# A change to a kernel

A Trainium2 kernel in Tile. Each change is traced through the code before it is run; then its result is given, and at the end why.

## The inputs

From the reference program:

~~~python
D_MODEL = 1024
BATCH = 1
SEQ = 512
DEPTH = 2
GRID_W = 64
N_HEADS = 16
HEAD_DIM = D_MODEL // N_HEADS
NA_ROWS = 8
NA_COLS = 16
NA_QCOLS = NA_COLS
NA_KCOLS = 2 * NA_COLS
GQA_KV_HEADS = 4
GQA_GROUP = N_HEADS // GQA_KV_HEADS
Q_BLOCK = 128
ROPE_THETA = 10000.0
ROPE_PAIRS = HEAD_DIM // 4
N_GROUPS = 4
EXPERTS_PER_GROUP = 8
N_EXPERTS = N_GROUPS * EXPERTS_PER_GROUP
TOP_K = 2
D_EXPERT = D_MODEL // 2
MOE_BLOCK = 128
N_MIXERS = 2
N_NA_LAYERS = (DEPTH + 1) // 2
N_GQA_LAYERS = DEPTH // 2
DEEPNORM_ALPHA = (2 * DEPTH) ** 0.25
DEEPNORM_BETA = (8 * DEPTH) ** -0.25
ADA_INIT = 0.2
LN_EPS = 1e-5
RMS_EPS = 1e-6
kernel_name = "hybrid_natten_gqa_hmoe_deepnorm"
_drawn_inputs = setup_inputs
def setup_inputs(seed: int = 0) -> dict:
    key = jax.random.key(seed)
    ks = jax.random.split(key, 20)
    f32 = jnp.float32
    D = D_MODEL
    inv = D ** -0.5
    kvd = GQA_KV_HEADS * HEAD_DIM
    def nrm(k, shape, scale):
        return jax.random.normal(k, shape, f32) * scale
    na_cols = jnp.concatenate([jnp.ones((2 * D,), f32), jnp.full((D,), DEEPNORM_BETA, f32)])
    gqa_cols = jnp.concatenate([jnp.ones((D + kvd,), f32), jnp.full((kvd,), DEEPNORM_BETA, f32)])
    return {
        "x": nrm(ks[0], (BATCH, SEQ, D), 1.0),
        "c": nrm(ks[1], (BATCH, D), 1.0),
        "ada_w": nrm(ks[2], (DEPTH, D, 6 * D), ADA_INIT * inv),
        "ada_b": nrm(ks[3], (DEPTH, 6 * D), 0.01),
        "ln_g": 1.0 + nrm(ks[4], (DEPTH, 2, D), 0.01),
        "ln_b": nrm(ks[5], (DEPTH, 2, D), 0.01),
        "na_w_qkv": nrm(ks[6], (N_NA_LAYERS, D, 3 * D), inv) * na_cols,
        "na_rpb": nrm(ks[7], (N_NA_LAYERS, N_HEADS, 2 * NA_ROWS - 1, 2 * NA_COLS - 1), 0.1),
        "na_w_o": nrm(ks[8], (N_NA_LAYERS, D, D), inv * DEEPNORM_BETA),
        "gqa_w_qkv": nrm(ks[9], (N_GQA_LAYERS, D, D + 2 * kvd), inv) * gqa_cols,
        "gqa_q_norm": 1.0 + nrm(ks[10], (N_GQA_LAYERS, HEAD_DIM), 0.01),
        "gqa_k_norm": 1.0 + nrm(ks[11], (N_GQA_LAYERS, HEAD_DIM), 0.01),
        "gqa_w_o": nrm(ks[12], (N_GQA_LAYERS, D, D), inv * DEEPNORM_BETA),
        "moe_w_group": nrm(ks[13], (DEPTH, D, N_GROUPS), inv),
        "moe_b_group": nrm(ks[14], (DEPTH, N_GROUPS), 0.01),
        "moe_w_expert": nrm(ks[15], (DEPTH, D, N_EXPERTS), inv),
        "moe_b_expert": nrm(ks[16], (DEPTH, N_EXPERTS), 0.01),
        "moe_w_gate": nrm(ks[17], (DEPTH, N_EXPERTS, D, D_EXPERT), inv),
        "moe_w_up": nrm(ks[18], (DEPTH, N_EXPERTS, D, D_EXPERT), inv),
        "moe_w_down": nrm(ks[19], (DEPTH, N_EXPERTS, D_EXPERT, D), (D_EXPERT ** -0.5) * DEEPNORM_BETA),
    }
def setup_inputs(seed=0):
    import zlib
    import numpy as np
    out = dict(_drawn_inputs(seed))
    spreads = {}
    factors = {'ada_b': 3.914,
     'na_rpb': 8.0,
     'gqa_q_norm': 26.347,
     'gqa_k_norm': 27.419,
     'moe_b_group': 6.971,
     'moe_b_expert': 6.032}
    for name, (base, spread) in spreads.items():
        noise = np.random.default_rng([zlib.crc32(name.encode()), seed]).standard_normal(out[name].shape)
        drawn = base * np.exp(spread * noise) if base else spread * noise
        out[name] = __import__('jax').numpy.asarray(drawn.astype(out[name].dtype))
    for name, factor in factors.items():
        out[name] = (out[name] * factor).astype(out[name].dtype)
    return out
~~~

## The kernel

This version passes the check below. Parts that the changes do not touch are left out, as marked.

~~~python
import numpy as np
from contextlib import ExitStack
import concourse.bass as bass
import concourse.tile as tile
from concourse import mybir
from concourse.bass import ds
F32 = mybir.dt.float32
F32R = mybir.dt.float32r
BF16 = mybir.dt.bfloat16
I32 = mybir.dt.int32
AF = mybir.ActivationFunctionType
OP = mybir.AluOpType
AX = mybir.AxisListType
PSUM = bass.MemoryType.PSUM
P = 128
D = 1024
S = 512
NT = S // P
KD = D // P
H = 16
HD = 64
E = 32
F = 512
CAP = 64
NITEM = 16
DEPTH = 2
ALPHA = (2 * DEPTH) ** 0.25
LN_EPS = 1e-5
RMS_EPS = 1e-6
BIG = 1.0e30
# ... lines 31 to 36 stand in the diff
    def __init__(self, ctx, tc, a, out, dbg=None):
# ... lines 38 to 43 stand in the diff
        self.held = [0, 0]
    def dump(self, name, ap):
        if name in self.dbg:
# ... lines 47 to 67 stand in the diff
                    add(("kv", c), a["wkv1"][c])
                for c in range(4):
                    add(("q1", c), a["wq1"][c])
            for h in range(2):
# ... lines 72 to 78 stand in the diff
                        for i in range(2):
                            add(("gu", l, 2 * j + i, n, kh), a["gu"][l, 2 * j + i, n, kh])
                for fh in range(2):
                    for i in range(2):
                        add(("dn", l, 2 * j + i, fh), a["dn"][l, 2 * j + i, fh])
            self.wend = getattr(self, "wend", []) + [len(wl)]
    def open_x(self, pool, l, n):
        self.wx, self.size = (pool, self.wend[l]), [NWB, n]
    def close_x(self):
        self.wx, self.size = None, [NWB, 0]
    def W(self, key):
        i = self.wpos[key]
        if key in self.wt:
# ... lines 92 to 101 stand in the diff
            self.held[n] += self.wi != i
            self.wi += 1
        return self.wt.pop(key)[0]
    def rstd(self, pool, v, n, eps, extra, tag, out=None):
        nc = self.nc
        t = pool.tile([P, n], F32, name=tag + "t", bufs=2)
        nc.vector.tensor_scalar(t, v, eps, None, op0=OP.add)
        r = pool.tile([P, n], F32, name=tag + "r", bufs=2)
        nc.scalar.activation(r, t, AF.Ln)
        nc.scalar.activation(r, r, AF.Exp, scale=-0.5)
# ... lines 112 to 118 left out
        out = r if out is None else out
        nc.vector.tensor_tensor(out, r, u, op=OP.mult)
        return out
    def mm(self, out, l, r, start, stop, **kw):
        self.nc.tensor.matmul(out, l, r, start=start, stop=stop, **kw)
    def tr(self, out, in_):
        self.nc.tensor.transpose(out, in_, self.ident)
    def act_table(self, name):
        self.tc.keep_in_program_order(self.nc.scalar.preload_act_table_set(name))
    def split(self, pool, src, shape, bufs):
        nc = self.nc
        h = pool.tile(list(shape), F32R, name="wh", bufs=bufs)
        lo = pool.tile(list(shape), F32R, name="wl", bufs=bufs)
        nc.scalar.activation(h, src, AF.Copy)
        nc.gpsimd.tensor_tensor(lo, src, h.bitcast(F32), op=OP.subtract)
# ... lines 134 to 140 stand in the diff
        self.close_x()
        def const(name, shape, pool=cst):
            t = pool.tile(list(shape), F32, name="c_" + name)
            nc.gpsimd.dma_start(t, a[name])
            return t
# ... lines 146 to 154 stand in the diff
        self.lnc = const("lnc", [P, DEPTH, 4, KD])
        self.mod = [cst.tile([P, F], F32, name=f"mod{l}") for l in range(DEPTH)]
        self.col = [cst.tile([P, 4, KD], F32, name=f"col{l}") for l in range(DEPTH)]
        self.late = False
        self.act_table("natural_log_exp_and_others")
        self.csil = cst.tile([P, KD], F32, name="csil")
        nc.scalar.activation(self.csil, self.cT, AF.Exp, scale=-1.0)
        nc.vector.tensor_scalar(self.csil, self.csil, 1.0, None, op0=OP.add)
        nc.vector.reciprocal(self.csil, self.csil)
        nc.vector.tensor_tensor(self.csil, self.cT, self.csil, op=OP.mult)
        self.cst = cst
        for l in range(DEPTH):
            self.layer(l)
    def late_consts(self):
        nc, a, cst = self.nc, self.a, self.cst
        self.iota64 = self.const("iota64", [P, CAP])
        self.iom = self.const("iom", [P, E])
        self.rb = [cst.tile([P, 36], F32, name=f"rb{l}") for l in range(DEPTH)]
        self.wr = [self.const(f"wr{l}", [P, KD, 36]) for l in range(DEPTH)]
        for l in range(DEPTH):
            nc.gpsimd.dma_start(self.rb[l], bcast(a[f"rb{l}"], [P, 36]))
        self.tri = cst.tile([P, P], BF16, name="trib")
# ... lines 177 to 179 left out
        self.ones = cst.tile([P, P], BF16, name="ones")
        nc.gpsimd.memset(self.ones, 1.0)
    def ada_cols(self, pool, mod, dst, js, tag):
        nc = self.nc
        pc = pool.tile([P, 4, NR], F32, name=tag)
        for i in range(4):
            self.mm(pc[:, i, :], mod[:, 128 * i:128 * i + 128], self.indc, True, True)
        for n, j, one in js:
            nc.vector.tensor_scalar(dst[:, n].rearrange("p (j i) -> p j i", j=2),
                                    pc[:, :, j:j + 2].rearrange("p i j -> p j i"), one, None, op0=OP.add)
    def row(self, ps, l, j):
# ... lines 191 to 197 stand in the diff
                s = self.csil[:, 4 * h + k:4 * h + k + 1]
                if h == 0 and k == 0:
# ... lines 200 to 208 stand in the diff
        g1 = pool.tile([P, D], F32, name="kd", bufs=1)
        for h in range(2):
            ps = pp.tile([P, F], F32, name="pj")
            self.row(ps, l, 4 + h)
            nc.vector.tensor_scalar(g1[:, 512 * h:512 * h + 512], ps, 1.0, None, op0=OP.add)
        for h in range(2):
            for kh in range(2):
                z = self.W(("wo", l, h, kh)).rearrange("p (k n) -> p k n", k=4)
                w[h, kh] = z
                nc.gpsimd.tensor_tensor(z, z, bcast(g1[:, None, 512 * h:512 * h + 512], [P, 4, F]), op=OP.mult)
        return w
    def fold_cols(self, out_s, out_b, g, b, sc, sh):
        nc = self.nc
# ... lines 222 to 238 stand in the diff
        V = qv.tile([P, NT, D], F32, name="V")
        V6 = qv.tile([P, NT - 1, D], F32, name="V6")
        QK = {(n, i): qv.tile([P, S], F32, name=f"qk{n}_{i}") for i in range(8) for n in range(2)}
        with tc.tile_pool(reuse_waits="tile", name="m0", bufs=1) as pool, tc.tile_pool(reuse_waits="tile", name="m0p", bufs=5, space=PSUM) as pp:
            Z = pool.tile([P, KD, 64], F32, name="Z")
            nc.gpsimd.memset(Z, 0.0)
            nc.vector.tensor_copy(Z[:, :, 32], self.csil)
            self.Zo = self.cst.tile([P, 64], F32, name="Zo")
            nc.gpsimd.memset(self.Zo, 0.0)
            nc.gpsimd.memset(self.Zo[:, 32:33], 1.0)
# ... lines 249 to 291 stand in the diff
                    for i in range(2):
                        wh, wl = self.split(pool, w[:, :, 128 * i:128 * i + 128], [P, 1024], 4)
                        wh, wl = (z.rearrange("p (k n) -> p k n", k=KD) for z in (wh, wl))
                        ps = pp.tile([P, S], F32, name="pj")
                        for k in range(KD):
                            self.mm(ps, wh[:, k], hH[:, k, :], k == 0, False)
                            self.mm(ps, wh[:, k], hL[:, k, :], False, False)
                            self.mm(ps, wl[:, k], hH[:, k, :], False, k == KD - 1)
                        q = QK[n, 2 * c + i]
                        if n == 0:
# ... lines 302 to 308 stand in the diff
            k0 = (0, 64, 192, 256)[b]
            ty = (0, 1, 1, 2)[b]
            po = rz = None
            for i in range(8):
                bi = pool.tile([P, 2, 256], F32, name="bias", bufs=3)
                nc.scalar.dma_start(bi, a["nab"][i, ty])
                if i % 4 == 0:
                    po = pp.tile([P, 4, P], F32, name="po", bufs=1)
                    rz = pool.tile([P, 4, 2], F32, name="rz", bufs=3)
                pr = pool.tile([P, 2, 256], F32, name="pr", bufs=4)
                s = pool.tile([P, 1, 2], F32, name="st", bufs=6)
                pss = [pp.tile([P, 256], F32, name="ps", bufs=3) for _ in range(2)]
                for h in range(2):
                    r = slice(64 * h, 64 * h + 64)
                    self.mm(pss[h], QK[0, i][r, 128 * b:128 * b + 128], QK[1, i][r, k0:k0 + 256], True, True)
                for h in range(2):
                    nc.vector.tensor_tensor_reduce(out=pr[:, h, :], in0=pss[h], in1=bi[:, h, :], scale=-1.0,
                                                   scalar=3.0e38, op0=OP.add, op1=OP.min, accum_out=s[:, 0, h:h + 1])
                for h in range(2):
                    nc.scalar.activation(pr[:, h, :], pr[:, h, :], AF.Exp, bias=s[:, 0, h:h + 1], scale=-1.0,
                                         accum_out=rz[:, i % 4, h:h + 1])
                pt = pp.tile([P, 2, 2, P], F32, name="pt")
                for h in range(2):
                    for kt in range(2):
                        self.tr(pt[:, h, kt, :], pr[:, h, 128 * kt:128 * kt + 128])
                t = pool.tile([P, 2, 2, P], F32, name="pts", bufs=3)
                nc.scalar.activation(t, pt, AF.Copy)
                for kt in range(2):
                    for h in range(2):
                        hs = slice(128 * i + 64 * h, 128 * i + 64 * h + 64)
                        vv = (V[:, kt, hs], V6[:, kt, hs], V6[:, 1 + kt, hs], V[:, 2 + kt, hs])[b]
                        self.mm(po[64 * h:64 * h + 64, i % 4, :], vv, t[:, h, kt, :], kt == 0, kt == 1)
# ... lines 341 to 343 left out
    def mixer1(self, st):
        nc, a, tc = self.nc, self.a, self.tc
        qv = st.enter_context(tc.tile_pool(reuse_waits="tile", name="qv1", bufs=1))
        kHL = [qv.tile([P, 4, S], F32R, name=n) for n in ("kHH", "kLL")]
        V = qv.tile([P, NT, 256], F32, name="V")
        qS = [qv.tile([P, NT, 4, P], F32R, name=f"qS{c}") for c in range(4)]
        with tc.tile_pool(reuse_waits="tile", name="m1", bufs=1) as pool, tc.tile_pool(reuse_waits="tile", name="m1p", bufs=3, space=PSUM) as pp:
            rt = pool.tile([P, 4, NT, HD], F32, name="rt")
            nc.gpsimd.dma_start(rt[:, 0:2], a["rope"])
            gn = pool.tile([P, 4, HD], F32, name="gn")
            for i in range(4):
                nc.gpsimd.dma_start(gn[:, i, :], bcast(a["gain"][i:i + 1], [P, HD]))
            for i in (2, 3, 0, 1):
                nc.gpsimd.tensor_tensor(rt[:, i], rt[:, i % 2], bcast(gn[:, i:i + 1, :], [P, NT, HD]), op=OP.mult)
            hH = pool.tile([P, KD, S], F32R, name="hTH")
# ... lines 359 to 365 stand in the diff
                for t in range(NT):
                    ts = slice(128 * t, 128 * t + 128)
                    ps = pp.tile([P, 4, HD], F32, name="pj")
                    po = ps.rearrange("p h d -> p (h d)")
                    for k in range(KD):
                        c = slice(256 * (k % 4), 256 * (k % 4) + 256)
                        wh, wl = hl[k // 4]
                        self.mm(po, hH[:, k, ts], wh[:, c], k == 0, False)
                        self.mm(po, hH[:, k, ts], wl[:, c], False, False)
                        self.mm(po, hL[:, k, ts], wh[:, c], False, k == KD - 1)
                    yield t, ps
            def rope(ps, t, which, ss):
                sq = pool.tile([P, 4, HD], F32, name="sq", bufs=1)
                nc.scalar.activation(sq, ps, AF.Square)
                nc.vector.tensor_reduce(ss[:, t, :], sq, axis=AX.X, op=OP.add)
                t1 = pool.tile([P, 4, HD], F32, name="t1", bufs=2)
                t2 = pool.tile([P, 4, HD], F32, name="t2", bufs=2)
                nc.vector.tensor_tensor(t1, ps, bcast(rt[:, 2 * which, t:t + 1, :], [P, 4, HD]), op=OP.mult)
# ... lines 384 to 386 left out
                for f in range(2):
                    nc.vector.tensor_tensor(tv[:, :, :, f, :], pv[:, :, :, 1 - f, :],
                                            bcast(sv[:, None, :, f, :], [P, 4, 2, 16]), op=OP.mult)
# ... lines 390 to 396 left out
            kk = {}
            for t, ps in proj(("kv", 0)):
                t1, t2 = rope(ps, t, 1, ss)
                kk[t] = pool.tile([P, 4, HD], F32, name="kk", bufs=4)
                nc.vector.tensor_tensor(kk[t], t1, t2, op=OP.add)
            r = root(ss, 1.0)
            for t in range(NT):
                nc.vector.tensor_tensor(kk[t], kk[t], bcast(r[:, t, :, None], [P, 4, HD]), op=OP.mult)
                kd = pool.tile([P, 2, 4, 2, HD], F32R, name="kd", bufs=1)
                for d in range(2):
                    nc.scalar.activation(kd[:, 0, :, d, :], kk[t], AF.Copy)
                nc.vector.tensor_tensor(kd[:, 1, :, 0, :], kk[t], kd[:, 0, :, 0, :].bitcast(F32), op=OP.subtract)
                nc.gpsimd.tensor_tensor(kd[:, 1, :, 1, :], kk[t], kd[:, 0, :, 1, :].bitcast(F32), op=OP.subtract)
                for n in range(2):
                    pt = pp.tile([P, 4, P], F32, name="pt")
                    for h in range(4):
                        self.tr(pt[:, h, :], kd[:, n, h].bitcast(F32))
                    if n:
                        nc.vector.tensor_copy(kHL[n][:, :, 128 * t:128 * t + 128], pt)
                    else:
                        nc.scalar.activation(kHL[n][:, :, 128 * t:128 * t + 128], pt, AF.Copy)
            for t, ps in proj(("kv", 1)):
                nc.scalar.activation(V[:, t, :], ps, AF.Copy)
            for c in range(4):
                ss = pool.tile([P, NT, 4], F32, name="ss", bufs=2)
                qq = {}
                for t, ps in proj(("q1", c)):
                    t1, t2 = rope(ps, t, 0, ss)
                    qq[t] = pool.tile([P, 4, HD], F32, name="kk", bufs=4)
                    nc.gpsimd.tensor_tensor(qq[t], t1, t2, op=OP.add)
                r = root(ss, HD ** -0.5)
                for t in range(NT):
                    nc.vector.tensor_tensor(qq[t], qq[t], bcast(r[:, t, :, None], [P, 4, HD]), op=OP.mult)
                    qd = pool.tile([P, 4, 2, HD], F32R, name="qd", bufs=2)
                    nc.scalar.activation(qd[:, :, 0, :], qq[t], AF.Copy)
                    nc.vector.tensor_tensor(qd[:, :, 1, :], qq[t], qd[:, :, 0, :].bitcast(F32), op=OP.subtract)
                    pt = pp.tile([P, 4, P], F32, name="pt")
                    for h in range(4):
                        self.tr(pt[:, h, :], qd[:, h].bitcast(F32))
                    nc.scalar.activation(qS[c][:, t], pt, AF.Copy)
            wo = self.load_wo(1, pool, pp)
            for h in range(2):
                pg = pp.tile([P, F], F32, name="pj")
                self.row(pg, 0, 16 + h)
                pb = pp.tile([P, F], F32, name="pj")
                self.row(pb, 0, 18 + h)
                for t in range(NT):
                    x = self.X[t][:, 512 * h:512 * h + 512]
                    nc.vector.tensor_tensor(x, x, pg, op=OP.mult)
                    nc.vector.tensor_tensor(x, x, pb, op=OP.add)
        def attention(t, pool, pp, oT):
            for i in range(2):
                PT = []
                rz = pool.tile([P, 4, 2], F32, name="rz", bufs=3)
                for x in range(2):
                    c = 2 * i + x
                    pT = pool.tile([P, NT, 4, P], F32, name="PT", bufs=3)
                    PT.append(pT)
                    for j in range(4):
                        ps = pp.tile([P, S], F32, name="ps", bufs=3)
                        for n in range(2):
                            self.mm(ps, qS[c][:, t, j, :], kHL[n][:, c, :], n == 0, n == 1)
                        s = pool.tile([P, 1], F32, name="st", bufs=6)
                        nc.vector.tensor_reduce(s[:, 0:1], ps, axis=AX.X, op=OP.max, negate=True)
                        pr = pool.tile([P, S], F32, name="pr", bufs=4)
                        nc.scalar.activation(pr, ps, AF.Exp, bias=s[:, 0:1], accum_out=rz[:, j, x:x + 1])
                        pt = pp.tile([P, NT, P], F32, name="pt")
                        for kt in range(NT):
                            self.tr(pt[:, kt, :], pr[:, 128 * kt:128 * kt + 128])
                        if j % 2:
                            nc.vector.tensor_copy(pT[:, :, j, :], pt)
                        else:
                            nc.scalar.activation(pT[:, :, j, :], pt, AF.Copy)
                po = pp.tile([P, 4, P], F32, name="po", bufs=1)
                for kt in range(NT):
                    for x in range(2):
                        c = 2 * i + x
                        self.mm(po[64 * x:64 * x + 64], V[:, kt, 64 * c:64 * c + 64], PT[x][:, kt], kt == 0, kt == 3)
                self.scaled(pool, pp, oT[:, 4 * i:4 * i + 4, :], po, rz)
        return attention, wo
    def scaled(self, pool, pp, dst, po, rz):
# ... lines 478 to 480 left out
        nc.vector.tensor_copy(e, bcast(rz[:, :, :, None], [P, 4, 2, 64]))
        pt = pp.tile([P, 4, P], F32, name="pt")
        for j in range(4):
            self.tr(pt[:, j, :], e[:, j].rearrange("p a b -> p (a b)"))
        r = pool.tile([P, 4, P], F32, name="rzb", bufs=1)
        nc.scalar.activation(r, pt, AF.Copy)
        nc.vector.tensor_tensor(dst, po, r, op=OP.mult)
    def layer(self, l):
        nc, a, tc, X = self.nc, self.a, self.tc, self.X
        st = ExitStack()
        attention, w = (self.mixer1 if l else self.mixer0)(st)
        with tc.tile_pool(reuse_waits="tile", name=f"wx{l}", bufs=NWX, side="right") as wx:
            self.open_x(wx, l, NWX)
            rs = ExitStack()
            wk = rs.enter_context(tc.tile_pool(reuse_waits="tile", name=f"wk{l}", bufs=1, side="right"))
            pp = rs.enter_context(tc.tile_pool(reuse_waits="tile", name=f"wkp{l}", bufs=2, space=PSUM))
            at = st.enter_context(tc.tile_pool(reuse_waits="tile", name=f"at{l}", bufs=1))
# ... lines 498 to 500 left out
            nc.vector.tensor_tensor(wr, self.wr[l], bcast(A2[:, 0, :, None], [P, KD, 36]), op=OP.mult)
            rb = wk.tile([P, 36], F32, name="rbs")
            ps = pp.tile([P, 36], F32, name="pt")
            for k in range(KD):
                self.mm(ps, bcast(A2[:, 1, k:k + 1], [P, P]), self.wr[l][:, k, :], k == 0, k == KD - 1)
            nc.vector.tensor_tensor(rb, ps, self.rb[l], op=OP.add)
            lg = wk.tile([P, NT, 36], F32, name="lg")
            def project(t, oT):
                for h in range(2):
                    pw = pp.tile([P, F], F32, name="pw")
                    for k in range(KD):
                        self.mm(pw, oT[:, k, :], w[h, k // 4][:, k % 4, :], k == 0, k == KD - 1)
                    x = X[t][:, 512 * h:512 * h + 512]
                    nc.vector.scalar_tensor_tensor(x, x, ALPHA, pw, op0=OP.mult, op1=OP.add)
                self.norm(wk, X[t])
                hx = wk.tile([P, KD, P], F32, name="hx", bufs=2)
                for g in range(2):
                    pt = pp.tile([P, 4, P], F32, name="pt")
                    for k in range(4):
                        self.tr(pt[:, k, :], X[t][:, 512 * g + 128 * k:512 * g + 128 * k + 128])
                    nc.scalar.activation(hx[:, 4 * g:4 * g + 4, :], pt, AF.Copy)
                pl = pp.tile([P, 36], F32, name="pt")
                for k in range(KD):
                    self.mm(pl, hx[:, k, :], wr[:, k, :], k == 0, k == KD - 1)
                nc.vector.tensor_tensor(lg[:, t, :], pl, rb, op=OP.add)
            oTs = []
            for t in range(NT):
                oTs.append(wk.tile([P, KD, P], F32, name="oT", bufs=2))
                attention(t, at, pp, oTs[t])
# ... lines 530 to 538 stand in the diff
            with tc.tile_pool(reuse_waits="tile", name=f"hp{l}", bufs=1) as hp:
                zH = [hp.tile([P, D], F32R, name=f"zH{t}") for t in range(NT)]
                zL = [hp.tile([P, D], F32R, name=f"zL{t}") for t in range(NT)]
                G2 = hp.tile([P, D], F32, name="G2")
                rt = {"pos": hp.tile([P, NT, E], F32, name="pos"), "gate": hp.tile([P, NT, E], F32, name="gate"),
                      "cnt": hp.tile([P, E], F32, name="cnt"), "nb": hp.tile([P, E], F32, name="nb"),
                      "tot": hp.tile([P, 1], I32, name="tot"), "A2": hp.tile([P, 2, KD], F32, name="A2x"),
                      "mv": hp.tile([P, NT, 2], F32, name="mvx"), "rs": hp.tile([P, 2, NT], F32, name="rsx")}
                nc.vector.tensor_copy(rt["A2"], A2)
                project(NT - 1, oTs[NT - 1])
                for t in (NT - 1,) + tuple(range(NT - 1)):
                    nc.scalar.activation(zH[t], X[t], AF.Copy)
                    nc.vector.tensor_tensor(zL[t], X[t], zH[t].bitcast(F32), op=OP.subtract)
                self.router(l, wk, pp, lg, rt)
                for h in range(2):
                    ps = pp.tile([P, F], F32, name="pw")
# ... lines 555 to 569 left out
    def norm(self, pool, z):
# ... lines 571 to 574 left out
        nc.vector.tensor_scalar(z, z, mv[:, 0:1], r, op0=OP.subtract, op1=OP.mult)
    def router(self, l, pool, pp, lg, rt):
# ... lines 577 to 582 left out
        iom4 = bcast(self.iom[:, None, 0:4], [P, NT, 4])
        iom32 = bcast(self.iom[:, None, :], [P, NT, E])
        def first(x, iom, m, w):
            b = lambda v: bcast(v[:, :, None], [P, NT, w])
            o = tl(NT, w)
            nc.vector.tensor_reduce(m, x, axis=AX.X, op=OP.max)
            nc.vector.tensor_tensor(o, x, b(m), op=OP.is_equal)
            nc.vector.tensor_tensor(o, o, iom, op=OP.mult)
            ix = tl(NT)
            nc.vector.tensor_reduce(ix, o, axis=AX.X, op=OP.min)
            nc.vector.tensor_tensor(o, iom, b(ix), op=OP.is_equal)
            return o
        gm = tl(NT)
        og = first(g4, iom4, gm, 4)
        nc.vector.tensor_scalar(og, og, 1.0, BIG, op0=OP.subtract, op1=OP.mult)
        le = tl(NT, E)
        nc.vector.tensor_tensor(le.rearrange("p t (g e) -> p t g e", g=4),
                                lg[:, :, 4:36].rearrange("p t (g e) -> p t g e", g=4),
                                bcast(og[:, :, :, None], [P, NT, 4, 8]), op=OP.add)
        m1, m2 = tl(NT), tl(NT)
        M0 = first(le, iom32, m1, E)
        nc.vector.scalar_tensor_tensor(le, M0, -2.0 * BIG, le, op0=OP.mult, op1=OP.add)
        M1 = first(le, iom32, m2, E)
        M = pool.tile([P, NT, E], BF16, name="Mb")
        nc.vector.tensor_tensor(M, M0, M1, op=OP.add)
        pr = pp.tile([P, 5, E], F32, name="pt")
        for t in (NT,) + tuple(range(NT)):
            for s in range(min(t, NT - 1) + 1):
                self.mm(pr[:, t, :], self.tri if s == t else self.ones, M[:, s, :], s == 0, s == min(t, NT - 1))
        nc.vector.scalar_tensor_tensor(rt["pos"], pr[:, 0:NT, :], 1.0, M, op0=OP.add, op1=OP.mult)
        nc.vector.tensor_scalar(rt["pos"], rt["pos"], 1.0, None, op0=OP.subtract)
# ... lines 614 to 618 left out
        nc.vector.tensor_reduce(rt["nb"], nb, axis=AX.X, op=OP.add)
        tot = tl(1)
        nc.vector.tensor_reduce(tot, rt["nb"], axis=AX.X, op=OP.add)
        nc.vector.tensor_copy(rt["tot"], tot)
        eg = tl(NT, 4)
        nc.vector.tensor_tensor(eg, g4, bcast(gm[:, :, None], [P, NT, 4]), op=OP.subtract)
        nc.scalar.activation(eg, eg, AF.Exp)
        e1 = tl(NT)
        nc.vector.tensor_tensor(e1, m2, m1, op=OP.subtract)
        nc.scalar.activation(e1, e1, AF.Exp)
        zg = tl(NT)
        nc.vector.tensor_reduce(zg, eg, axis=AX.X, op=OP.add)
# ... lines 631 to 636 left out
        nc.vector.tensor_tensor(M0, M0, bcast(ga[:, :, None], [P, NT, E]), op=OP.mult)
        nc.vector.tensor_tensor(M1, M1, bcast(gb[:, :, None], [P, NT, E]), op=OP.mult)
        nc.vector.tensor_tensor(rt["gate"], M0, M1, op=OP.add)
    def overflow(self, l, zH, zL, G2, rt):
        nc, a, X, tc = self.nc, self.a, self.X, self.tc
        rv = nc.values_load(rt["tot"][0:1, 0:1], min_val=0, max_val=NITEM)
        with tc.If(rv > 0), tc.tile_pool(reuse_waits="tile", name=f"ov{l}", bufs=1) as pool, tc.tile_pool(reuse_waits="tile", name=f"ovp{l}", bufs=1, space=PSUM) as pp:
            off = pool.tile([P, E], F32, name="off")
            sh = pool.tile([P, 2, 64], F32, name="sh")
            nc.vector.memset(sh, 0.0)
            nc.vector.tensor_copy(sh[:, 0, 32:64], rt["nb"])
            for i, d in enumerate((1, 2, 4, 8, 16)):
                nc.vector.tensor_tensor(sh[:, (i + 1) % 2, 32:64], sh[:, i % 2, 32:64],
                                        sh[:, i % 2, 32 - d:64 - d], op=OP.add)
            nc.vector.tensor_tensor(off, sh[:, 1, 32:64], rt["nb"], op=OP.subtract)
            io = self.iota64
            c1, c2, df = (pool.tile([P, NITEM, E], F32, name=f"c{i}") for i in range(3))
            nc.vector.tensor_tensor(df, bcast(io[:, 0:NITEM, None], [P, NITEM, E]),
                                    bcast(off[:, None, :], [P, NITEM, E]), op=OP.subtract)
            nc.vector.tensor_scalar(c1, df, 0.0, None, op0=OP.is_ge)
            nc.vector.tensor_tensor(c2, df, bcast(rt["nb"][:, None, :], [P, NITEM, E]), op=OP.is_lt)
            nc.vector.tensor_tensor(c1, c1, c2, op=OP.mult)
            nc.vector.tensor_scalar(df, df, float(CAP), float(CAP), op0=OP.mult, op1=OP.add)
            nc.vector.tensor_tensor(df, df, c1, op=OP.mult)
            sub = pool.tile([P, NITEM], F32, name="sub")
            nc.vector.tensor_reduce(sub, df, axis=AX.X, op=OP.add)
            nc.vector.tensor_tensor(c2, c1, bcast(io[:, None, 0:E], [P, NITEM, E]), op=OP.mult)
            ef = pool.tile([P, NITEM], F32, name="ef")
            nc.vector.tensor_reduce(ef, c2, axis=AX.X, op=OP.add)
            ei = pool.tile([P, NITEM], I32, name="ei")
            nc.vector.tensor_copy(ei, ef)
            with tc.For_i(0, rv, 1) as it:
                es = nc.sync.value_load(ei[0:1, ds(it, 1)], min_val=0, max_val=E - 1)
                cs = pool.tile([P, E], F32, name="cs")
                nc.vector.tensor_copy(cs, c1[:, ds(it, 1), :].rearrange("p a e -> p (a e)"))
                so = pool.tile([P, 1], F32, name="so")
                nc.vector.tensor_copy(so, sub[:, ds(it, 1)])
                csb = bcast(cs[:, None, :], [P, NT, E])
# ... lines 675 to 678 left out
                nc.vector.tensor_reduce(pe, tm, axis=AX.X, op=OP.add)
                nc.vector.tensor_scalar(pe, pe, so, None, op0=OP.subtract)
                nc.vector.tensor_tensor(tm, rt["gate"], csb, op=OP.mult)
                nc.vector.tensor_reduce(ge, tm, axis=AX.X, op=OP.add)
                oh = pool.tile([P, NT, CAP], F32R, name="oh")
                nc.vector.tensor_tensor(oh, bcast(io[:, None, :], [P, NT, CAP]),
                                        bcast(pe[:, :, None], [P, NT, CAP]), op=OP.is_equal)
                xT = pool.tile([P, KD, CAP], F32, name="xTo")
                pg = pp.tile([P, KD, CAP], F32, name="gc")
                for k in range(KD):
                    for t in range(NT):
                        for x, hh in ((0, zH), (1, zL)):
                            self.mm(pg[:, k, :], hh[t][:, 128 * k:128 * k + 128], oh[:, t, :],
# ... lines 692 to 696 left out
                for n in range(2):
                    gu[n] = pp.tile([CAP, F], F32, name=f"gu{n}")
                    for kh in range(2):
                        w = pool.tile([P, 4, F], F32, name="ow")
                        nc.sync.dma_start(w, a["gu"][l, ds(es, 1), n, kh].rearrange("a p (k n) -> (a p) k n", k=4))
                        for k in range(4):
                            self.mm(gu[n], xT[:, 4 * kh + k, :], w[:, k, :], kh == 0 and k == 0, kh == 1 and k == 3)
                h = pool.tile([CAP, F], F32, name="h")
# ... lines 705 to 711 left out
                pd = pp.tile([CAP, 2, F], F32, name="pd")
                for fh in range(2):
                    w = pool.tile([P, 2, D], F32, name="ow")
                    nc.sync.dma_start(w, a["dn"][l, ds(es, 1), fh].rearrange("a p (k n) -> (a p) k n", k=2))
                    for f in range(2):
                        for x in range(2):
                            self.mm(pd[:, x, :], hT[:, 2 * fh + f, :], w[:, f, 512 * x:512 * x + 512],
                                    fh == 0 and f == 0, fh == 1 and f == 1)
                psl = pp.tile([CAP, 4], F32, name="tp")
                for t in range(NT):
                    self.mm(psl[:, 0:1], oh[:, t, :].bitcast(F32), ge[:, t:t + 1], t == 0, t == NT - 1)
                gs = pool.tile([CAP, 1], F32, name="gs")
                nc.vector.tensor_copy(gs, psl[:, 0:1])
                y = pool.tile([CAP, D], F32, name="y")
                nc.vector.scalar_tensor_tensor(y, pd.rearrange("p a n -> p (a n)"), gs, G2[0:CAP],
                                               op0=OP.mult, op1=OP.mult)
                pt = pp.tile([CAP, NT, P], F32, name="tp")
                for t in range(NT):
                    self.tr(pt[:, t, :], oh[:, t, :].bitcast(F32))
                ot = pool.tile([CAP, NT, P], F32, name="OTo")
                nc.vector.tensor_copy(ot, pt)
                for t in range(NT):
                    for x in range(2):
                        pc = pp.tile([P, F], F32, name="gc")
                        self.mm(pc, ot[:, t, :], y[:, 512 * x:512 * x + 512], True, True)
                        xs = X[t][:, 512 * x:512 * x + 512]
                        nc.vector.tensor_tensor(xs, xs, pc, op=OP.add)
            tick = pool.tile([P, 1], F32, name="tick")
            nc.scalar.activation(tick, X[0][:, 0:1], AF.Copy)
            self.act_table("natural_log_exp_and_others")
            for t in range(NT):
                self.stats(pool, X[t], rt["mv"][:, t, :])
            self.scales(pool, rt)
    def moe(self, l, zH, zL, G2, rt):
        nc, a, X, tc = self.nc, self.a, self.X, self.tc
        NQ = E // 4
        with tc.tile_pool(reuse_waits="tile", name=f"mo{l}", bufs=2) as pool, tc.tile_pool(reuse_waits="tile", name=f"mop{l}", bufs=1, space=PSUM) as pp:
            OH, xT, OT, GS, YH, YL = {}, {}, {}, {}, {}, {}
            def onehot(q):
                OH[q] = pool.tile([P, NT, 4, CAP], F32R, name="OH")
                nc.vector.tensor_tensor(OH[q], bcast(self.iota64[:, None, None, :], [P, NT, 4, CAP]),
                                        bcast(rt["pos"][:, :, 4 * q:4 * q + 4, None], [P, NT, 4, CAP]), op=OP.is_equal)
            def gather(q):
                xT[q] = pool.tile([P, KD, 256], F32, name="xT")
                oh = OH[q].rearrange("p t e s -> p t (e s)")
                for kk in range(KD // 2):
                    ps = pp.tile([P, 2, 256], F32, name="gc", bufs=2)
                    for k2 in range(2):
                        k = 2 * kk + k2
# ... lines 761 to 771 left out
            def slots(q):
                oh = OH[q].rearrange("p t e s -> p t (e s)").bitcast(F32)
                for i in range(2):
                    j = 2 * q + i
                    pt = pp.tile([P, NT, P], F32, name="tp", bufs=2)
# ... lines 777 to 804 left out
            def expert_pair(j, mid):
                q, o = j // 2, 128 * (j % 2)
                gu = []
                for n in range(2):
                    g = pp.tile([P, F], F32, name=f"gu{n}")
                    gu.append(g)
                    for kh in range(2):
                        w = [self.W(("gu", l, 2 * j + i, n, kh)).rearrange("p (k n) -> p k n", k=4) for i in range(2)]
                        for k in range(4):
                            kk = 4 * kh + k
# ... lines 815 to 821 left out
                pt = pp.tile([P, 4, P], F32, name="tp", bufs=2)
# ... lines 823 to 864 left out
        with tc.tile_pool(reuse_waits="tile", name=f"fi{l}", bufs=4) as pool, tc.tile_pool(reuse_waits="tile", name=f"fip{l}", bufs=4, space=PSUM) as pp:
# ... lines 866 to 969 left out
~~~

## The check

Each version is built for the chip and then run in the instruction-level simulator with its race detector on. The run must end, and the outputs must be finite and agree with the reference within bounds. A version can fail by a data race, a semaphore race, a deadlock, NaN or inf, wrong values, a read of memory that it has not written, or a refusal by the build. The simulator fills memory that was never written with NaN and refuses most reads of bytes that still belong to an earlier tile. Tile gives a tile its slot at its first write; tiles of one tag take their slots in the order in which the code first writes them, while other ready work may be reordered; a deadlock over slots is found when the kernel is built.

## Change 1, to the kernel above

~~~diff
--- before.py
+++ after.py
@@ -31,6 +31,8 @@
 NWB = 5
 NWX = 4
 NR = 20
+VADA = (1, 2, 2)
+QADA = (1,) * 8
 def bcast(ap, shape):
     return ap.to_broadcast(shape)
 class Trunk:
@@ -38,6 +40,11 @@
         self.ctx, self.tc, self.nc, self.a, self.out = ctx, tc, tc.nc, a, out
         self.dbg = dbg or {}
         self.wl = []
+        rest = [(0, j) for j in range(4, 12)] + [(1, j) for j in range(12)]
+        take = lambda n: [rest.pop(0) for _ in range(n)]
+        self.vada = [take(n) for n in VADA]
+        self.qada = [take(n) for n in QADA]
+        self.pada = rest
         self.wi = 0
         self.wt = {}
         self.wpos = {}
@@ -47,21 +54,32 @@
             self.nc.gpsimd.dma_start(self.dbg[name], ap)
     def plan(self):
         a, wl = self.a, self.wl
-        def add(key, ap):
+        def add(key, ap, dst=None):
             self.wpos[key] = len(wl)
-            wl.append((key, ap))
-        def ada(l, js):
+            wl.append((key, ap, dst))
+        def ada(l, *js):
             for j in js:
                 for h in range(2):
                     add(("ada", l, j, h), a["ada"][l, j, h])
-        ada(0, range(0, 4))
-        for h in range(2):
-            for kh in range(2):
-                add(("v", h, kh), a["wv"][h, kh])
+        def xs(h):
+            for t in range(NT):
+                c = slice(512 * h, 512 * h + 512)
+                add(("x", t, h), a["x"][t][:, c], self.X[t][:, c])
+        ada(0, 0)
+        xs(0)
+        ada(0, 2)
+        add(("v", 0, 0), a["wv"][0, 0])
+        xs(1)
+        ada(0, 1, 3)
+        for v, js in zip(((0, 1), (1, 0), (1, 1)), self.vada):
+            add(("v", *v), a["wv"][v])
+            for z in js:
+                ada(*z)
         for c in range(4):
             for n in range(2):
                 add(("qk", n, c), a["wqk"][n, c])
-                ada(0, (4 + 2 * c + n,))
+                for z in self.qada[2 * c + n]:
+                    ada(*z)
         for l in range(DEPTH):
             if l:
                 for c in range(2):
@@ -72,7 +90,8 @@
                 for kh in range(2):
                     add(("wo", l, h, kh), a["wo"][l, h, kh])
             if l == 0:
-                ada(1, range(12))
+                for z in self.pada:
+                    ada(*z)
             for j in range(E // 2):
                 for n in range(2):
                     for kh in range(2):
@@ -92,10 +111,14 @@
             self.held[self.wt[key][1]] -= 1
         while self.wi < len(self.wl):
             fit = [n for n in (1, 0) if self.held[n] < self.size[n] and (n == 0 or self.wi < self.wx[1])]
-            if not fit:
+            if not fit and self.wl[self.wi][2] is None:
                 break
+            k, ap, t = self.wl[self.wi]
+            if t is not None:
+                self.nc.sync.dma_start(t, ap)
+                self.wi += 1
+                continue
             n = fit[0]
-            k, ap = self.wl[self.wi]
             t = (self.wx[0] if n else self.wpool).tile([P, 2048], F32, name="wx" if n else "wt")
             self.nc.sync.dma_start(t, ap)
             self.wt[k] = (t, n)
@@ -134,7 +157,6 @@
         return h, lo
     def run(self):
         tc, nc, ctx, a = self.tc, self.nc, self.ctx, self.a
-        self.plan()
         cst = ctx.enter_context(tc.tile_pool(name="cst", bufs=1))
         self.wpool = ctx.enter_context(tc.tile_pool(name="wp", bufs=NWB))
         ctx.enter_context(tc.manual_schedule(engines={mybir.EngineType.SP}))
@@ -146,9 +168,8 @@
         self.const = const
         self.X = []
         for t in range(NT):
-            x = cst.tile([P, D], F32, name=f"X{t}")
-            nc.sync.dma_start(x, a["x"][t])
-            self.X.append(x)
+            self.X.append(cst.tile([P, D], F32, name=f"X{t}"))
+        self.plan()
         self.ident = const("ident", [P, P])
         self.cT = const("c", [P, KD])
         self.indc = const("indc", [P, NR])
@@ -191,7 +212,7 @@
         self.mm(ps, bcast(self.indc[:, j:j + 1], [P, P]), self.mod[l], True, True)
     def dve_ada(self, pool, pp, l, j):
         nc = self.nc
-        acc = pool.tile([P, F], F32, name="dacc", bufs=2)
+        acc = pool.tile([P, F], F32, name="dacc", bufs=4)
         for h in range(2):
             w = self.W(("ada", l, j, h)).rearrange("p (k n) -> p k n", k=4)
             for k in range(4):
@@ -200,9 +221,17 @@
                     nc.vector.tensor_scalar(acc, w[:, k, :], s, None, op0=OP.mult)
                 else:
                     nc.vector.scalar_tensor_tensor(acc, w[:, k, :], s, acc, op0=OP.mult, op1=OP.add)
-        ps = pp.tile([32, F], F32, name="pt", bufs=2)
-        self.mm(ps, self.Zo[:, 32 - j:64 - j], acc, True, True)
-        nc.vector.tensor_tensor(self.mod[l][0:32], self.mod[l][0:32], ps, op=OP.add)
+        self.accs.append((j, acc))
+        if len(self.accs) == 4:
+            self.flush(pp, l)
+    def flush(self, pp, l):
+        n = 32 * len(self.accs)
+        if n:
+            ps = pp.tile([P, F], F32, name="pt", bufs=2)
+            for i, (j, acc) in enumerate(self.accs):
+                self.mm(ps[32 * i:32 * i + 32], self.Zo[:, 32 - j:64 - j], acc, True, True, tile_position=(0, 32 * i))
+            self.nc.vector.tensor_tensor(self.mod[l][0:n], self.mod[l][0:n], ps[0:n], op=OP.add)
+        self.accs = []
     def load_wo(self, l, pool, pp):
         nc = self.nc
         w = {}
@@ -222,17 +251,18 @@
         nc.vector.tensor_tensor(out_s, g, sc, op=OP.mult)
         nc.vector.tensor_tensor(out_b, b, sc, op=OP.mult)
         nc.vector.tensor_tensor(out_b, out_b, sh, op=OP.add)
-    def make_hT(self, hH, hL, sc, sh, pool, pp):
+    def transp(self, k, pp, tag):
+        ps = pp.tile([P, S], F32, name=tag)
+        for t in range(NT):
+            self.tr(ps[:, 128 * t:128 * t + 128], self.X[t][:, 128 * k:128 * k + 128])
+        return ps
+    def put_hT(self, k, ps, hH, hL, sc, sh, pool):
         nc = self.nc
-        for k in range(KD):
-            ps = pp.tile([P, S], F32, name="pj")
-            for t in range(NT):
-                self.tr(ps[:, 128 * t:128 * t + 128], self.X[t][:, 128 * k:128 * k + 128])
-            f = pool.tile([P, S], F32, name="hf", bufs=2)
-            nc.scalar.activation(f, ps, AF.Identity, scale=sc[:, k:k + 1], bias=sh[:, k:k + 1])
-            nc.vector.tensor_copy(hH[:, k, :], f)
-            eng = nc.gpsimd if k % 2 else nc.vector
-            eng.tensor_tensor(hL[:, k, :], f, hH[:, k, :].bitcast(F32), op=OP.subtract)
+        nc.scalar.activation(hH[:, k, :], ps, AF.Identity, scale=sc[:, k:k + 1], bias=sh[:, k:k + 1])
+        f = pool.tile([P, S], F32, name="hf", bufs=2)
+        nc.vector.tensor_scalar(f, ps, sc[:, k:k + 1], sh[:, k:k + 1], op0=OP.mult, op1=OP.add)
+        eng = nc.gpsimd if k % 2 else nc.vector
+        eng.tensor_tensor(hL[:, k, :], f, hH[:, k, :].bitcast(F32), op=OP.subtract)
     def mixer0(self, st):
         nc, a, tc = self.nc, self.a, self.tc
         qv = st.enter_context(tc.tile_pool(reuse_waits="tile", name="qv0", bufs=1))
@@ -249,43 +279,64 @@
             for l in range(DEPTH):
                 nc.gpsimd.memset(self.mod[l], 0.0)
                 nc.gpsimd.dma_start(self.mod[l][0:NR], a["adab"][l])
-            modA = pool.tile([P, F], F32, name="modA")
-            pada = pp.tile([P, F], F32, name="pada", bufs=1)
-            for j in range(4):
-                for h in range(2):
-                    w = self.W(("ada", 0, j, h)).rearrange("p (k n) -> p k n", k=4)
-                    for k in range(4):
-                        self.mm(pada[32 * k:32 * k + 32], Z[:, 4 * h + k, 32 - j:64 - j], w[:, k, :],
-                                start=(j == 0 and h == 0), stop=(j == 3 and h == 1), tile_position=(0, 32 * k))
-            nc.vector.tensor_copy(modA, pada)
-            nc.vector.tensor_tensor(modA[0:32], modA[0:32], self.mod[0][0:32], op=OP.add)
             c1 = pool.tile([P, 2, KD], F32, name="c1")
-            self.ada_cols(pp, modA, c1, ((0, 2, 1.0), (1, 0, 0.0)), "pj")
             hH = pool.tile([P, KD, S], F32R, name="hTH")
             hL = pool.tile([P, KD, S], F32R, name="hTL")
-            self.make_hT(hH, hL, c1[:, 0], c1[:, 1], pool, pp)
+            def first(g):
+                modA = pool.tile([P, F], F32, name="modA", bufs=2)
+                ps = pp.tile([P, F], F32, name="pada", bufs=1)
+                x = {}
+                for j in (g, 2 + g):
+                    for h in range(2):
+                        w = self.W(("ada", 0, j, h)).rearrange("p (k n) -> p k n", k=4)
+                        for k in range(4):
+                            self.mm(ps[32 * k:32 * k + 32], Z[:, 4 * h + k, 32 - j:64 - j], w[:, k, :],
+                                    start=(j == g and h == 0), stop=(j == 2 + g and h == 1), tile_position=(0, 32 * k))
+                    if j == g:
+                        for k in range(4 * g, 4 * g + 4):
+                            x[k] = self.transp(k, pp, "pt" if g else "pj")
+                            if g:
+                                break
+                nc.vector.tensor_copy(modA, ps)
+                nc.vector.tensor_tensor(modA[0:32], modA[0:32], self.mod[0][0:32], op=OP.add)
+                pc = pp.tile([P, 4, NR], F32, name="pt")
+                for i in range(4):
+                    self.mm(pc[:, i, :], modA[:, 128 * i:128 * i + 128], self.indc, True, True)
+                k4 = slice(4 * g, 4 * g + 4)
+                nc.vector.tensor_scalar(c1[:, 0, k4], pc[:, :, 2 + g], 1.0, None, op0=OP.add)
+                nc.vector.tensor_copy(c1[:, 1, k4], pc[:, :, g])
+                for k in range(4 * g, 4 * g + 4):
+                    self.put_hT(k, x[k] if k in x else self.transp(k, pp, "pt"), hH, hL, c1[:, 0], c1[:, 1], pool)
+            self.accs = []
+            first(0)
             self.late_consts()
-            for h in range(2):
-                acc = [pp.tile([P, S], F32, name="pj") for _ in range(NT)]
-                for kh in range(2):
-                    w = self.W(("v", h, kh))
-                    for kk in range(2):
-                        wh, wl = self.split(pool, w[:, 1024 * kk:1024 * kk + 1024], [P, 1024], 4)
-                        for k2 in range(2):
-                            k = 4 * kh + 2 * kk + k2
-                            c = slice(512 * k2, 512 * k2 + 512)
-                            for t in range(NT):
-                                ts = slice(128 * t, 128 * t + 128)
-                                self.mm(acc[t], hH[:, k, ts], wh[:, c], k == 0, False)
-                                self.mm(acc[t], hH[:, k, ts], wl[:, c], False, False)
-                                self.mm(acc[t], hL[:, k, ts], wh[:, c], False, k == KD - 1)
-                c = slice(512 * h, 512 * h + 512)
-                for t in range(NT):
-                    nc.vector.tensor_copy(V[:, t, c], acc[t])
-                    if t < NT - 1:
-                        nc.scalar.activation(V6[0:64, t, c], acc[t][64:128], AF.Copy)
-                    if t:
-                        nc.scalar.activation(V6[64:128, t - 1, c], acc[t][0:64], AF.Copy)
+            vs = [((0, 0), ())] + list(zip(((0, 1), (1, 0), (1, 1)), self.vada))
+            for (h, kh), js in vs:
+                if kh == 0:
+                    acc = [pp.tile([P, S], F32, name="pj") for _ in range(NT)]
+                w = self.W(("v", h, kh))
+                for kk in range(2):
+                    wh, wl = self.split(pool, w[:, 1024 * kk:1024 * kk + 1024], [P, 1024], 4)
+                    for k2 in range(2):
+                        k = 4 * kh + 2 * kk + k2
+                        c = slice(512 * k2, 512 * k2 + 512)
+                        for t in range(NT):
+                            ts = slice(128 * t, 128 * t + 128)
+                            self.mm(acc[t], hH[:, k, ts], wh[:, c], k == 0, False)
+                            self.mm(acc[t], hH[:, k, ts], wl[:, c], False, False)
+                            self.mm(acc[t], hL[:, k, ts], wh[:, c], False, k == KD - 1)
+                if (h, kh) == (0, 0):
+                    first(1)
+                if kh:
+                    c = slice(512 * h, 512 * h + 512)
+                    for t in range(NT):
+                        nc.vector.tensor_copy(V[:, t, c], acc[t])
+                        if t < NT - 1:
+                            nc.scalar.activation(V6[0:64, t, c], acc[t][64:128], AF.Copy)
+                        if t:
+                            nc.scalar.activation(V6[64:128, t - 1, c], acc[t][0:64], AF.Copy)
+                for z in js:
+                    self.dve_ada(pool, pp, *z)
             for c in range(4):
                 for n in range(2):
                     w = self.W(("qk", n, c)).rearrange("p (k n) -> p k n", k=KD)
@@ -302,7 +353,9 @@
                             nc.vector.tensor_scalar(q, ps, HD ** -0.5, None, op0=OP.mult)
                         else:
                             nc.scalar.activation(q, ps, AF.Copy)
-                    self.dve_ada(pool, pp, 0, 4 + 2 * c + n)
+                    for z in self.qada[2 * c + n]:
+                        self.dve_ada(pool, pp, *z)
+            self.flush(pp, 1)
             self.ada_cols(pp, self.mod[0], self.col[0], ((2, 8, 1.0), (3, 6, 0.0)), "pj")
             wo = self.load_wo(0, pool, pp)
         def attention(b, pool, pp, oT):
@@ -359,7 +412,8 @@
             hL = pool.tile([P, KD, S], F32R, name="hTL")
             c1 = pool.tile([P, 2, KD], F32, name="c1")
             self.fold_cols(c1[:, 0], c1[:, 1], self.lnc[:, 0, 2], self.lnc[:, 0, 3], self.col[1][:, 0], self.col[1][:, 1])
-            self.make_hT(hH, hL, c1[:, 0], c1[:, 1], pool, pp)
+            for k in range(KD):
+                self.put_hT(k, self.transp(k, pp, "pj"), hH, hL, c1[:, 0], c1[:, 1], pool)
             def proj(key):
                 w = self.W(key)
                 hl = [self.split(pool, w[:, 1024 * x:1024 * x + 1024], [P, 1024], 4) for x in range(2)]
@@ -530,9 +584,11 @@
                 if t:
                     project(t - 1, oTs[t - 1])
                 if l == 0:
-                    for j in range(3 * t, 3 * t + 3):
-                        self.dve_ada(at, pp, 1, j)
+                    n = len(self.pada)
+                    for z in self.pada[n * t // NT:n * (t + 1) // NT]:
+                        self.dve_ada(at, pp, *z)
                     if t == NT - 1:
+                        self.flush(pp, 1)
                         self.ada_cols(pp, self.mod[1], self.col[1],
                                       ((0, 2, 1.0), (1, 0, 0.0), (2, 8, 1.0), (3, 6, 0.0)), "pt")
             st.close()
~~~

### Trace

1. The hunks in order.
 - `VADA`, `QADA`: the ada column blocks are dealt into `self.vada`, `self.qada`, `self.pada`.
 - `plan`: entries gain `dst`; X halves are interleaved with weights; ada order changes.
 - `W`: entries with a `dst` are sent straight to X on SP without a slot.
 - `run`: `plan()` moves after the X tiles are made; the old X loads go.
 - `dve_ada`, `flush`: tag `dacc` goes from 2 to 4 buffers; four results share one PSUM bank in `pt` by column tile.
 - `transp`, `put_hT` replace `make_hT`; the PSUM tag is a parameter.
 - `mixer0`: `first(g)`, `modA` with bufs=2, `pada`, `pt`, `pj`; V loop interleaved with `first(1)` and `dve_ada`.
 - `mixer1`: the same transposes under `pj`. `layer`: `pada` sliced over t, then a flush.

2. Can a flush mix layers? `rest` is (0,4..11), (1,0..11). `vada` takes (0,4), then (0,5),(0,6), then (0,7),(0,8). `qada` takes (0,9..11),(1,0..4). Groups of four are (0,4..7), (0,8..11), (1,0..3), leaving (1,4) for `self.flush(pp, 1)`. `pada` is (1,5..11), n=7, slices 0:1, 1:3, 3:5, 5:7; one full flush (1,5..8), then three entries, rows 0..95. `self.mod[l]` is never mixed.

3. Are rows 32i+j of `mod` summed? `modA` in the starting version already put partial sums at 32k+j and read them through `indc`, so `indc` folds the blocks. `nc.gpsimd.memset(self.mod[l], 0.0)` covers all 128 partitions. The four matmuls write different quadrants of one bank with start=True; the Trainium skill's PSUM page makes the zero region bank × quadrants written, so none clears another's bits.

4. Can an X load sit behind a weight load that needs X? First call, i=0: entry 0 is loaded uncounted, entry 1 makes held 1, entries 2–5 are X first halves, 6, 7, 8 make held 4, entries 9–12 are X second halves, 13 makes held 5, 14 breaks. Six tiles use five slots; only entry 13 waits, for entry 0's readers, and those are matmuls with `Z`. All X loads are ahead of it on SP. No cycle there.

5. Does consumption follow plan order? First: ada 0, 2; v(0,0); ada 1, 3; v(0,1); (0,4); v(1,0); (0,5),(0,6); v(1,1); (0,7),(0,8); then qk with one ada each, then wo, then `pada`. The plan lists the same. Keys `("v", *v)` match `("v", h, kh)`. `fit[0]` is never reached empty, since the `dst` branch continues first.

6. `first(g)` values. j = g and 2+g; start at j==g, h==0, stop at j==2+g, h==1, per quadrant. Row 32k+g holds shift, 32k+2+g scale. `pc[:, :, 2+g]` goes to `c1[:, 0, k4]`, [P,4] both sides. v(0,0) reads k=0..3, written by `first(0)`; v(0,1) reads k=4..7, after `first(1)`. Values agree with the old path.

7. PSUM banks in `m0p`, whose default is bufs=5: `pj` 5, `pada` 1, and formerly `pt` with bufs=2, exactly 8 banks. Now `pc = pp.tile([P, 4, NR], F32, name="pt")` and `ps = pp.tile([P, S], F32, name=tag)` with tag `pt` carry no bufs, so they ask for the pool's 5; `flush` still asks for 2. The printed design (`if g: break`, one early transpose) plainly counts on 2. Taken at 5, the sum is 5+5+1 = 11 banks of 8. How the builder settles two counts for one tag is not stated; only the smaller one would fit.

8. SBUF grew: `dacc` by 4096 bytes, `modA` by 2048. The sum while `m0` is open, per partition:
 - `qv0`: V 16384, V6 12288, 16 QK tiles × 2048 = 32768; 61440.
 - `wp`: 5 × 8192 = 40960.
 - `cst`: X 16384, ident 512, mod 4096, wr 2304, rb about 320, lnc 256, col 256, Zo 256, iota64 256, iom 128, trib and ones 512, c, csil, indc about 160; about 25440.
 - `m0`: Z 2048, modA 4096, c1 64, hH and hL 32768, wh and wl 4 × 4096 each = 32768, dacc 8192, hf 4096, kd (`g1`) 4096; 88128.
 Total 215968.

9. Against what limit? The Trainium skill's SBUF page gives about 208 KiB usable after the descriptor scratch. The total is about 3,100 over. Without the two growths it was 209824, about 3,000 under, which agrees with a passing start.

10. Is that limit plausible for the other phase? `mixer1` in the starting code: qv1 53248, wp 40960, cst about 25440, and m1 4096+1024+32768+64+4096+32768+1024+4096+4096+4096+4096+128 = 92352; 212000 plus small `root` temporaries. That just fits about 208 KiB, so the passing code is consistent with the limit. No tag removed by the change gives space back in `m0`: `hf` keeps 2 buffers.

11. Remaining places. `put_hT` reads one PSUM input per instruction and writes F32R from ScalarE; the GpSimd subtraction reads only SBUF `f` and `hH`. `hL` uses VectorE's affine against ScalarE's rounded `hH`; any last-bit difference is absorbed in `hL`. `accs` carried over t stay in `at`, which outlives the final flush before `st.close()`. `self.accs = []` comes before the first `dve_ada`.

12. Weighing. The dataflow, weight order and flush grouping hold up. Two allocation faults are met at the build: SBUF in `m0` about 3 KB past the limit, and tag `pt` asking for 5 banks beside 5 and 1. Either would stop the build before any simulated instruction. The remaining doubt is how the builder resolves mixed `bufs` and the exact usable size. The forecast is a refusal for space.

Verdict before the run: the build refuses it (chance of passing: 14 in 100).

### Result

The version was refused by the build.

~~~text
AssertionError: In a pool, same tags must have the same bufs, align_bytes and offset, but bufs 2 != 5 or align_bytes 32 != 32 or offset None != None for pt
  line 545, in layer: attention, w = (self.mixer1 if l else self.mixer0)(st)
  line 339, in mixer0: self.dve_ada(pool, pp, *z)
  line 226, in dve_ada: self.flush(pp, l)
  line 230, in flush: ps = pp.tile([P, F], F32, name="pt", bufs=2)
~~~

## Trying a fix

Step 7 found it: in `m0p`, `pc` and `transp` inherit 5 for `pt`, while line 230 in `flush` asks for 2. Both must ask for 2, making 5+1+2 banks. Steps 8 and 9 add a space excess, which moving `g1` onto `wh` removes.

~~~diff
--- before.py
+++ after.py
@@ -236,5 +236,5 @@
         nc = self.nc
         w = {}
-        g1 = pool.tile([P, D], F32, name="kd", bufs=1)
+        g1 = pool.tile([P, D], F32, name="wh", bufs=4)
         for h in range(2):
             ps = pp.tile([P, F], F32, name="pj")
@@ -253,5 +253,5 @@
         nc.vector.tensor_tensor(out_b, out_b, sh, op=OP.add)
     def transp(self, k, pp, tag):
-        ps = pp.tile([P, S], F32, name=tag)
+        ps = pp.tile([P, S], F32, name=tag, **({"bufs": 2} if tag == "pt" else {}))
         for t in range(NT):
             self.tr(ps[:, 128 * t:128 * t + 128], self.X[t][:, 128 * k:128 * k + 128])
@@ -300,5 +300,5 @@
                 nc.vector.tensor_copy(modA, ps)
                 nc.vector.tensor_tensor(modA[0:32], modA[0:32], self.mod[0][0:32], op=OP.add)
-                pc = pp.tile([P, 4, NR], F32, name="pt")
+                pc = pp.tile([P, 4, NR], F32, name="pt", bufs=2)
                 for i in range(4):
                     self.mm(pc[:, i, :], modA[:, 128 * i:128 * i + 128], self.indc, True, True)
~~~

Every `pt` request in `m0p` now asks for 2, so the tag agrees and 8 banks suffice. `g1` reuses a 4096-byte `wh` slot after the last split, bringing step 8's total to 211872, below about 212,800. The early transpose and `pc` fill both `pt` slots, but `pc` is freed first. The main risk is `at0`, where `dacc` also grows by 4096 bytes beside partly unprinted `wk` tiles. A pass is more likely than not. Chance of passing: 66 in 100.

The patched version was refused by the build.

~~~text
ValueError: Not enough space for pool "at0" with 32.28125 kb per partition, max_allocated=0 in MemoryType.SB. There was 29.59375 kb per partition left
  Pool allocated at kernel.py:551
  line 1019, in kernel: trunk(tc, aps, out)
  line 946, in trunk: with ExitStack() as ctx:
~~~

### A second try, on top of the first

The mismatch over `pt` is gone, and the build now stops at another fault: pool `at0` wants 32.28125 kb per partition and 29.59375 kb are left, 2752 bytes short. The requests, with `e` likely a single 2048-byte buffer, count `bias` 6144, `rz` 96, `pr` 8192, `st` 192 after padding, `pts` 6144, `dacc` 8192, `e` and `rzb` 2048 each: 33056 bytes, the message's figure. The change set it off by taking `dacc` from 2 to 4 buffers of 2048 bytes; at 28960 the pool would have fitted. Four results must live until `flush` as it is written, so fewer `dacc` buffers would undo the grouping by four. A repair that keeps it has to free 2752 bytes elsewhere. Each `pr` tile of `mixer0` is finished within its own `i`, so two buffers suffice and free 4096.

~~~diff
--- before.py
+++ after.py
@@ -369,5 +369,5 @@
                     po = pp.tile([P, 4, P], F32, name="po", bufs=1)
                     rz = pool.tile([P, 4, 2], F32, name="rz", bufs=3)
-                pr = pool.tile([P, 2, 256], F32, name="pr", bufs=4)
+                pr = pool.tile([P, 2, 256], F32, name="pr", bufs=2)
                 s = pool.tile([P, 1, 2], F32, name="st", bufs=6)
                 pss = [pp.tile([P, 256], F32, name="ps", bufs=3) for _ in range(2)]
~~~

`at0` falls to 28960 bytes against 30304 left. A third `pr` tile now waits for the transposes of the one two steps earlier, which come before it in program order, so no cycle arises. `at1` keeps its own `pr` with 4 buffers and its old size. What remains is untested: the stacked flush by column tile, the X loads inside the weight stream and the values. The trace supports those, so a pass is likelier than not. Chance of passing: 76 in 100.

The patched version passed the check.

The runs confirm equal `pt` counts and that `at0` now fits; the patched version was not run on a chip. The patch cures both faults and gives up two `pr` buffers of `mixer0`. `bias` and `pts` at 2 each would free the same 4096 bytes. One buffer for `e` was a guess at a left-out line that the total bears out. Moving `g1` was never tested alone, so its need is not proven.

## Why change 1 failed

Two rules decide the case. The first message states that one tag in a pool has one buffer count; a request that gives none takes the pool's. In the starting kernel the printed `pt` requests in `m0p` came from `dve_ada` alone, while transposes and `ada_cols` used `pj`, so nothing could disagree.

The second rule is that a pool's tags, each size times its buffers, must fit what the open pools leave. With `dacc` at 2 buffers, `at0` was 4096 bytes smaller and fitted. `dve_ada` runs both in `mixer0` and in `layer`, so the larger count lands in `m0` and again in `at0`. The first refusal, raised while `mixer0` was traced, hid the second.

On a chip. The build refuses this version, so no program exists and nothing reaches a chip.

The trace in hindsight. The verdict was right, but step 12 was wrong about why the build would stop first. Step 7 decided it: it saw the two counts for `pt`, then turned to a bank sum and left the rule as unknown.

Step 12 is false in "The forecast is a refusal for space": the first refusal names no space shortage. Its "tag `pt` asking for 5 banks beside 5 and 1" is not the fault that stopped the build either: the message names the unequal counts, not a bank total. Space did fail once that was mended, but in `at0`, a pool that steps 8 to 10 never sum. Step 8 sums only the phase of `m0`, and step 10 turns to `mixer1`; `dacc` also grows in `at`, as `self.dve_ada(at, pp, *z)` shows.

Whether the excess of step 9 in `m0` would itself have been refused was not run: the patched version had already moved `g1` to `wh` when the build reached `at0`.

To carry over. When a change adds or alters a `pool.tile` under a tag that the same pool uses elsewhere, compare its `bufs`, `align_bytes` and `offset` with every other request for that tag, counting a missing `bufs` as the pool's default. When it raises a buffer count or a tile size in a helper, sum the space of every pool that the helper is called with.
